# A change to a kernel

A Trainium2 kernel in Tile. Each change is traced through the code before it is run; then its result is given, and at the end why.

## The inputs

From the reference program:

~~~python
D_MODEL = 1024
BATCH = 1
SEQ = 2048
DEPTH = 1
DEC_BATCH = 8
DEC_SEQ = 8
PAST_LEN = 16384
PAGE_SIZE = 128
D_MIX = 2 * D_MODEL
W_POOL = D_MIX // 2
W_LRU = D_MIX - W_POOL
POOL_WINDOWS = (2, 4, 8, 16)
N_POOL_GROUPS = 4
POOL_GROUP = W_POOL // N_POOL_GROUPS
POOL_BUF = 15
LRU_HEADS = 8
LRU_HEAD_DIM = W_LRU // LRU_HEADS
CONV_WIDTH = 4
CONV_BUF = CONV_WIDTH - 1
LRU_C = 8.0
NORM_EPS = 1e-6
D_IN = 2 * W_POOL + 2 * W_LRU
kernel_name = "hymba_pool_rglru_decoder_step"
_drawn_inputs = setup_inputs
def setup_inputs(seed: int = 0) -> dict:
    key = jax.random.key(seed)
    ks = jax.random.split(key, 20)
    f32 = jnp.float32
    a0 = jax.random.uniform(ks[15], (DEPTH, W_LRU), f32, 0.9, 0.999)
    a_base = a0 ** (1.0 / LRU_C)
    return {
        "x_prompt": jax.random.normal(ks[0], (BATCH, SEQ, D_MODEL), f32),
        "x_sample": jax.random.normal(ks[1], (DEC_BATCH, DEC_SEQ, D_MODEL), f32),
        "state_pool": jax.random.normal(ks[2], (DEPTH, DEC_BATCH, POOL_BUF, W_POOL), f32),
        "state_conv": jax.random.normal(ks[3], (DEPTH, DEC_BATCH, CONV_BUF, W_LRU), f32),
        "state_lru": 0.5 * jax.random.normal(ks[4], (DEPTH, DEC_BATCH, W_LRU), f32),
        "norm_pre": 1.0 + 0.1 * jax.random.normal(ks[5], (DEPTH, D_MODEL), f32),
        "norm_post": 1.0 + 0.1 * jax.random.normal(ks[6], (DEPTH, D_MODEL), f32),
        "w_in": jax.random.normal(ks[7], (DEPTH, D_MODEL, D_IN), f32) * D_MODEL ** -0.5,
        "pool_w": jax.random.normal(ks[8], (DEPTH, N_POOL_GROUPS, POOL_GROUP, POOL_GROUP), f32) * POOL_GROUP ** -0.5,
        "pool_scale": 1.0 + 0.1 * jax.random.normal(ks[9], (DEPTH, W_POOL), f32),
        "conv_w": jax.random.normal(ks[10], (DEPTH, CONV_WIDTH, W_LRU), f32) * CONV_WIDTH ** -0.5,
        "conv_b": 0.02 * jax.random.normal(ks[11], (DEPTH, W_LRU), f32),
        "lru_wa": jax.random.normal(ks[12], (DEPTH, LRU_HEADS, LRU_HEAD_DIM, LRU_HEAD_DIM), f32) * LRU_HEAD_DIM ** -0.5,
        "lru_ba": 0.02 * jax.random.normal(ks[13], (DEPTH, W_LRU), f32),
        "lru_wx": jax.random.normal(ks[14], (DEPTH, LRU_HEADS, LRU_HEAD_DIM, LRU_HEAD_DIM), f32) * LRU_HEAD_DIM ** -0.5,
        "lru_bx": 0.02 * jax.random.normal(ks[16], (DEPTH, W_LRU), f32),
        "lru_lam": jnp.log(a_base) - jnp.log1p(-a_base),
        "w_out": jax.random.normal(ks[17], (DEPTH, D_MIX, D_MODEL), f32) * D_MIX ** -0.5,
    }
def setup_inputs(seed=0):
    import zlib
    import numpy as np
    out = dict(_drawn_inputs(seed))
    spreads = {}
    factors = {'lru_ba': 8.0, 'lru_bx': 7.673}
    for name, (base, spread) in spreads.items():
        noise = np.random.default_rng([zlib.crc32(name.encode()), seed]).standard_normal(out[name].shape)
        drawn = base * np.exp(spread * noise) if base else spread * noise
        out[name] = __import__('jax').numpy.asarray(drawn.astype(out[name].dtype))
    for name, factor in factors.items():
        out[name] = (out[name] * factor).astype(out[name].dtype)
    return out
~~~

## The kernel

This version passes the check below. Parts that the changes do not touch are left out, as marked.

~~~python
import math
from contextlib import ExitStack
import numpy as np
import concourse.bass as bass
import concourse.tile as tile
from concourse import mybir
from concourse._compat import with_exitstack
F32 = mybir.dt.float32
F32R = mybir.dt.float32r
I32 = mybir.dt.int32
AF = mybir.ActivationFunctionType
ALU = mybir.AluOpType
P = 128
D = 1024
KT = D // P
T_P = 2048
N_S, S_S = 8, 8
T_ALL = T_P + N_S * S_S
CW = 426
CHUNKS = [(s, min(s + CW, T_ALL)) for s in range(0, T_ALL, CW)]
NCH = len(CHUNKS)
LAST = NCH - 1
XO = 16
XR = [(s - (XO if e == T_ALL else 0), e) for s, e in CHUNKS]
assert all(b - a <= CW for a, b in XR)
PW = T_P - CHUNKS[LAST][0]
PB = 15
CB = 3
SP_ST = PB + S_S
SC_ST = CB + S_S
W_LRU_LAST = PW + N_S * SC_ST
TW = max(PB + CW, W_LRU_LAST, 512)
EW = max(PB + CW, PB + PW + N_S * SP_ST, 512)
NG = 4
WINDOWS = (2, 4, 8, 16)
NH = 8
NBLK = 16
EPS = 1e-6
LOG2E = 1.4426950408889634
LN2_HI = 0.693359375
LN2_LO = -2.12194440e-4
ROUND = 12582912.0
PIECE = 512
C_SCALE, C_CW, C_CB, C_BA, C_BX, C_LAM, C_NP = 0, 8, 40, 48, 56, 64, 72
N_PAR = 80
WIN_LATE = (3,)
T3, T1, T2, T4 = range(4)
# ... lines 48 to 56 stand in the diff
N_TT = (T_ALL + P - 1) // P
@with_exitstack
def hymba_kernel(
    ctx: ExitStack,
    tc: tile.TileContext,
    xt: bass.AP,
    x: bass.AP,
    w_in: bass.AP,
    w_pair: bass.AP,
    w_pt: bass.AP,
    pool_w: bass.AP,
    lru_w: bass.AP,
    w_out: bass.AP,
    par: bass.AP,
    norm_post: bass.AP,
    st_pool: bass.AP,
    st_conv: bass.AP,
    st_lru: bass.AP,
    y: bass.AP,
    o_pool: bass.AP,
    o_conv: bass.AP,
    o_lru: bass.AP,
):
    nc = tc.nc
    sb = ctx.enter_context(tc.tile_pool(name="sb", bufs=1))
    ps = ctx.enter_context(tc.tile_pool(name="ps", bufs=4, space=bass.MemoryType.PSUM))
    def t_tile(name, dtype=F32):
        return sb.tile([P, TW], dtype, tag="t", bufs=T_BUFS, name=name)
    def e_tile(name):
        return sb.tile([P, EW], F32, tag="e", bufs=E_BUFS, name=name)
    def raw_tile(name):
        return sb.tile([P, 512], F32, tag="raw", bufs=RAW_BUFS, name=name)
    def half_tile(name, dtype=F32R):
        return sb.tile([P, 2, 4 * P], dtype, tag="whl", bufs=8, name=name)
    def z_psum(name):
        return ps.tile([P, 512], F32, tag="z", bufs=4, name=name)
    def s_psum(name):
        return ps.tile([P, 512], F32, tag="s", bufs=4, name=name)
    def split(hi, lo, src, hi_eng, lo_eng):
        if hi_eng is nc.scalar:
            hi_eng.copy(out=hi, in_=src)
        else:
            hi_eng.tensor_copy(out=hi, in_=src)
# ... lines 100 to 120 left out
    def softplus4():
        lam = parT[:, C_LAM:C_LAM + NH]
        V = nc.vector
# ... lines 124 to 126 left out
        V.tensor_scalar(out=m, in0=lam, scalar1=-1.0, scalar2=0.0, op0=ALU.mult, op1=ALU.max)
        V.scalar_tensor_tensor(out=z, in0=lam, scalar=-1.0, in1=lam, op0=ALU.mult, op1=ALU.max)
        V.tensor_scalar(out=n, in0=z, scalar1=LOG2E, scalar2=126.0, op0=ALU.mult, op1=ALU.min)
        V.tensor_scalar(out=n, in0=n, scalar1=ROUND, scalar2=-ROUND, op0=ALU.add, op1=ALU.add)
        V.scalar_tensor_tensor(out=r, in0=n, scalar=LN2_HI, in1=z, op0=ALU.mult, op1=ALU.subtract)
        V.scalar_tensor_tensor(out=r, in0=n, scalar=LN2_LO, in1=r, op0=ALU.mult, op1=ALU.add)
        V.tensor_scalar(out=r, in0=r, scalar1=-1.0, scalar2=None, op0=ALU.max)
        V.tensor_scalar(out=q, in0=r, scalar1=1.0 / math.factorial(8), scalar2=None, op0=ALU.mult)
        for i in range(7, 0, -1):
            V.scalar_tensor_tensor(out=q, in0=q, scalar=1.0 / math.factorial(i), in1=r, op0=ALU.add, op1=ALU.mult)
        V.tensor_scalar(out=n, in0=n, scalar1=-1.0, scalar2=127.0, op0=ALU.mult, op1=ALU.add)
        V.tensor_copy(out=n8, in_=n)
        V.tensor_scalar(out=n8, in0=n8, scalar1=23, scalar2=None, op0=ALU.logical_shift_left)
        V.scalar_tensor_tensor(out=e, in0=q, scalar=1.0, in1=n8.bitcast(F32), op0=ALU.add, op1=ALU.mult)
        V.tensor_scalar(out=q, in0=e, scalar1=2.0, scalar2=None, op0=ALU.add)
        V.reciprocal(out=q, in_=q)
        V.tensor_tensor(out=e, in0=e, in1=q, op=ALU.mult)
        V.tensor_tensor(out=r, in0=e, in1=e, op=ALU.mult)
        V.tensor_scalar(out=q, in0=r, scalar1=1.0 / 15, scalar2=None, op0=ALU.mult)
        for i in range(6, 0, -1):
            V.scalar_tensor_tensor(out=q, in0=q, scalar=1.0 / (2 * i + 1), in1=r, op0=ALU.add, op1=ALU.mult)
        V.scalar_tensor_tensor(out=q, in0=q, scalar=1.0, in1=e, op0=ALU.add, op1=ALU.mult)
        V.scalar_tensor_tensor(out=q, in0=q, scalar=2.0, in1=m, op0=ALU.mult, op1=ALU.add)
        V.tensor_scalar(out=lam4, in0=q, scalar1=4.0, scalar2=None, op0=ALU.mult)
    mixed = tc.dram_tile([P, NBLK, T_ALL], F32, name="mixed")
    def load_w(blk):
        t = []
        for h in range(2):
            r = raw_tile(f"wr{blk}_{h}")
            nc.sync.dma_start(out=r, in_=w_in[blk, :, 512 * h:512 * (h + 1)])
            t.append(half_tile(f"w{blk}_{h}"))
            split(t[h][:, 0, :], t[h][:, 1, :], r, nc.scalar, nc.gpsimd)
        return t
    def load_small(src, n, name):
        r = raw_tile(name + "r")
        nc.sync.dma_start(out=r[:, :n], in_=src)
        return split_small(r, n, name)
    def split_small(r, n, name):
        t = sb.tile([P, 2, 512], F32R, tag="sw", bufs=1, name=name)
        split(t[:, 0, :n], t[:, 1, :n], r[:, :n], nc.scalar, nc.gpsimd)
        return t
    wtd = tc.dram_tile([P, 4, KT, PIECE], F32, name="wtd")
    s2d = tc.dram_tile([P, N_PAIR, 2, PIECE], F32, name="s2d")
    def tp_tile(name):
        return sb.tile([P, 512], F32, tag="tp", bufs=4, name=name)
    def half_slot(name, dtype):
        return sb.tile([P, KT * CW], dtype, tag="xn", bufs=2 * NCH, name=name)
    xn = [None] * NCH
    xraw = [None] * NCH
    def load_x(c, k0, k1):
        lo, hi = XR[c]
        W = hi - lo
        if xraw[c] is None:
            xraw[c] = half_slot(f"xr{c}", F32)
        dst = xraw[c][:, k0 * W:k1 * W].rearrange("p (k t) -> p k t", t=W)
        return nc.sync.dma_start(out=dst, in_=xt[:, k0:k1, lo:hi])
    def x_part(c, k):
        lo, hi = XR[c]
        W = hi - lo
        if xraw[c] is not None:
            return xraw[c][:, k * W:(k + 1) * W]
        t = raw_tile(f"x{c}_{k}")[:, :W]
        nc.sync.dma_start(out=t, in_=xt[:, k, lo:hi])
        return t
    tok = sb.tile([P, 3, N_TT], F32, name="tok")
    nc.vector.memset(tok, 1.0)
    rs = sb.tile([P, 2, N_TT], F32R, name="rs")
    tok_box = {}
    def load_tok(i, slot, pos):
        lo, hi = i * P, min((i + 1) * P, T_ALL)
        t = tok_box[i] = slot[:hi - lo, pos * D:(pos + 1) * D]
        nc.sync.dma_start(out=t, in_=x[lo:hi, :])
# ... lines 199 to 204 stand in the diff
        V.tensor_scalar(out=ms, in0=ms, scalar1=1.0 / D, scalar2=EPS, op0=ALU.mult, op1=ALU.add)
        nc.scalar.activation(out=r, in_=ms, func=AF.Ln)
        nc.scalar.activation(out=r, in_=r, func=AF.Exp, scale=-0.5)
        V.tensor_tensor(out=u, in0=ms, in1=r, op=ALU.mult)
        V.scalar_tensor_tensor(out=u, in0=u, scalar=-0.5, in1=r, op0=ALU.mult, op1=ALU.mult)
        V.scalar_tensor_tensor(out=r, in0=u, scalar=1.5, in1=r, op0=ALU.add, op1=ALU.mult)
        V.tensor_copy(out=rs[:, 0, i0:i1], in_=r)
        V.tensor_tensor(out=rs[:, 1, i0:i1], in0=r, in1=rs[:, 0, i0:i1].bitcast(F32), op=ALU.subtract)
    def r_parts(c):
        lo, hi = XR[c]
        for i in range(lo // P, (hi - 1) // P + 1):
            n = min(P, T_ALL - i * P)
            yield i, n, max(lo, i * P), min(hi, i * P + n)
    def r_rows(c):
        lo, hi = XR[c]
        R = s_psum(f"r{c}")[:, :hi - lo]
        for i, n, a, b in r_parts(c):
            for h in range(2):
# ... lines 223 to 229 stand in the diff
        los = []
        def lo():
# ... lines 232 to 238 stand in the diff
            n = 1 if xraw[c] is None or (c == 1 and k < 2) else 2
            if n == 1 or k % 2:
                k0 = k + 1 - n
                if n == 2:
                    src = xraw[c][:, k0 * W:(k + 1) * W]
                p = slice(k0 * W, (k + 1) * W)
                nc.scalar.copy(out=xn[c][0][:, p], in_=src)
                lo()
                los.append((p, src))
                for j in squares.get(k, ()):
                    tok_square(j)
                    if j in reload:
                        i, slot, pos = reload[j]
                        load_tok(i, slots[slot], pos)
        lo()
        return last
    def lo_part(c, p, src, eng):
        eng.tensor_tensor(out=xn[c][1][:, p], in0=src, in1=xn[c][0][:, p].bitcast(F32), op=ALU.subtract)
    def w_k(w, k):
        if len(w) == 2:
            return (w[k // 4][:, i, (k % 4) * P:(k % 4 + 1) * P] for i in range(2))
        o = k % 2 * 256 + w[4] * P
        return (w[k // 2][:, i, o:o + P] for i in range(2))
    def z_k(out, w, c, k, ext=False):
        W = XR[c][1] - XR[c][0]
        o = 0 if ext or c < LAST else XO
        wh, wl = w_k(w, k)
        xh, xl = (xn[c][i][:, k * W + o:(k + 1) * W] for i in range(2))
        nc.tensor.matmul(out, lhsT=wh, rhs=xh, start=(k == 0), stop=False)
        nc.tensor.matmul(out, lhsT=wh, rhs=xl, start=False, stop=False)
        nc.tensor.matmul(out, lhsT=wl, rhs=xh, start=False, stop=(k == KT - 1))
    def z_matmul(w, c, name, ext=False):
        lo, hi = XR[c] if ext else CHUNKS[c]
        out = z_psum(name)[:, :hi - lo]
        for k in range(KT):
            z_k(out, w, c, k, ext)
        return out
    def mm3(out, terms):
        n = len(terms)
        for i, (wh, wl, ah, al) in enumerate(terms):
            nc.tensor.matmul(out, lhsT=wh, rhs=ah, start=(i == 0), stop=False)
            nc.tensor.matmul(out, lhsT=wh, rhs=al, start=False, stop=False)
            nc.tensor.matmul(out, lhsT=wl, rhs=ah, start=False, stop=(i == n - 1))
# ... lines 282 to 284 left out
        return sb.tile([P, 16], F32, tag="hist", bufs=4, name=name)
    def pool_evac(blk, j, c, Z, hist, rs):
# ... lines 287 to 290 left out
        elif hist is not None:
# ... lines 292 to 294 left out
        elif c < LAST:
# ... lines 296 to 314 left out
    def pool_window(blk, g, c, E):
# ... lines 316 to 319 left out
        while sh < w:
            dst = (t_tile if g == 0 and c < LAST else e_tile)(f"s{blk}_{c}_{sh}")
            last = 2 * sh == w
            first = PB if last else 2 * sh - 1
            nc.vector.tensor_tensor(
                out=dst[:, first:L], in0=src[:, first:L], in1=src[:, first - sh:L - sh], op=ALU.add
# ... lines 326 to 357 left out
    def pool_mm(g, c, ds, sgs, pw):
        Ys = []
        for j in range(2):
# ... lines 361 to 364 left out
            Ys.append(Y)
        return Ys
    def pool_out(g, c, sgs, Ys):
        lo, hi = CHUNKS[c]
        for j in range(2):
# ... lines 370 to 372 left out
            stores.append(nc.sync.dma_start(out=mixed[:, blk, lo:hi], in_=sgs[j]))
# ... lines 374 to 379 left out
        l = sb.tile([P, 512], F32R, tag="raw", bufs=RAW_BUFS, name=f"wtl{g}_{q}")
# ... lines 381 to 393 left out
    def w_combos():
        for k in range(KT):
            r = {}
            for i, j in ((0, 0), (1, 1), (0, 1), (1, 0)):
                r[i, j] = tp_tile(f"wo{k}_{i}{j}")
# ... lines 399 to 416 left out
    def pool_direct(g, c, ds, sgs):
        lo, hi = CHUNKS[c]
        for j in range(2):
# ... lines 420 to 422 left out
            stores.append(nc.sync.dma_start(out=mixed[:, blk, lo:hi], in_=sgs[j]))
    def pool_tail(g, c, ds, sgs, pw):
        pool_out(g, c, sgs, pool_mm(g, c, ds, sgs, pw))
    def conv_stage(b, c, U, hist):
# ... lines 427 to 443 left out
        xs = e_tile(f"xs{b}_{c}")[:, :n]
        nc.scalar.activation(
            out=xs, in_=U if c < LAST else E[:, CB:CB + n], func=AF.Identity,
            scale=col(C_CW + 8 * CB, b), bias=col(C_CB, b))
        for k in range(CB):
            nc.vector.scalar_tensor_tensor(
                out=xs, in0=E[:, k:k + n], scalar=col(C_CW + 8 * k, b), in1=xs, op0=ALU.mult, op1=ALU.add)
# ... lines 451 to 458 left out
        return nh, xs
    def conv_split(b, c, xs):
        n = xs.shape[-1]
        xh = t_tile(f"xh{b}_{c}", F32R)[:, :n]
        xl = t_tile(f"xl{b}_{c}", F32R)[:, :n]
        split(xh, xl, xs, nc.scalar, nc.gpsimd)
        return xh, xl
    def gate_matmuls(b, c, xh, xl):
        lw = lws[:, :, 256 * (b % 2):256 * (b % 2) + 256]
        n = xh.shape[-1]
        R = s_psum(f"r{b}_{c}")[:, :n]
        I = s_psum(f"i{b}_{c}")[:, :n]
# ... lines 471 to 473 left out
    def lru_gates(b, c, xs, R, I):
        n = xs.shape[-1]
# ... lines 476 to 482 left out
        nc.gpsimd.tensor_tensor(out=gi, in0=gi, in1=xs, op=ALU.mult)
        return r, gi, v
    def lru_scan(b, c, r, gi, v, prev_h):
# ... lines 486 to 494 left out
        nc.vector.tensor_tensor_scan(
            out=h, data0=v, data1=gi, initial=0.0 if c == 0 else prev_h, op0=ALU.mult, op1=ALU.add)
# ... lines 497 to 502 left out
        lo, hi = CHUNKS[c]
# ... lines 504 to 508 left out
            nc.gpsimd.tensor_copy(
                out=ol[:, b, 1:].rearrange("p (s t) -> p s t", t=1), in_=seq8(h, PW, SC_ST, SC_ST - 1, 1))
            nc.gpsimd.tensor_tensor(out=sg[:, :PW], in0=sg[:, :PW], in1=h[:, :PW], op=ALU.mult)
            s3 = sg[:, PW:W].rearrange("p (s t) -> p s t", t=S_S)
            nc.gpsimd.tensor_tensor(out=s3, in0=s3, in1=seq8(h, PW, SC_ST, CB, S_S), op=ALU.mult)
    def lru_store(s):
        b, c = STEPS[s]
        lo, hi = CHUNKS[c]
        nc.sync.dma_start(out=mixed[:, 8 + b, lo:hi], in_=S[s]["sg"])
    V, G, A = nc.vector, nc.gpsimd, nc.scalar
    wA, wB = ([half_tile(f"w{n}{q}") for q in range(4)] for n in "AB")
    wraw = [[raw_tile(f"wr{i}{q}") if (i + q) % 2 == 0 else tp_tile(f"wr{i}{q}") for q in range(4)] for i in range(2)]
    def load_wq(i, q, eng=nc.sync):
        eng.dma_start(out=wraw[i][q], in_=w_pair[i, q])
    def wq_hi(i, q, eng):
        (eng.copy if eng is A else eng.tensor_copy)(out=(wA, wB)[i][q][:, 0, :], in_=wraw[i][q])
    def wq_lo(i, q, eng):
        w = (wA, wB)[i][q]
        eng.tensor_tensor(out=w[:, 1, :], in0=wraw[i][q], in1=w[:, 0, :].bitcast(F32), op=ALU.subtract)
    def x_hi(k):
        A.activation(out=xn[0][0][:, k * CW:(k + 1) * CW], in_=x_part(0, k), func=AF.Copy, scale=col(C_NP, k))
    def x_lo(k):
        p = slice(k * CW, (k + 1) * CW)
        V.scalar_tensor_tensor(out=xn[0][1][:, p], in0=x_part(0, k), scalar=col(C_NP, k),
                               in1=xn[0][0][:, p].bitcast(F32), op0=ALU.mult, op1=ALU.subtract)
    xn[0] = half_slot("xh0", F32R), half_slot("xl0", F32R)
    slots = [half_slot(f"tok{i}", F32) for i in range(3)]
    r0 = sb.tile([P, LATE], F32, tag="late", bufs=1, name="r0")[:, :CW]
    Z0 = [z_psum(n)[:, :CW] for n in ("v0_0", "v1_0", "g0_0", "g1_0")]
    prevE0, ds0 = [None, None], []
    with tc.manual_schedule():
        nc.sync.dma_start(out=parT, in_=par)
        load_x(0, 0, 1)
        load_wq(0, 0)
        load_x(0, 1, 2)
        load_wq(1, 0)
        for q in range(1, 4):
            if q == 3:
                for i in (3, 4):
                    load_tok(i, slots[0], i % 3)
            for k in range(2 * q, 2 * q + 2):
                load_x(0, k, k + 1)
            load_wq(0, q)
            if q == 3:
# ... lines 553 to 561 stand in the diff
            for _ in range(n):
                nc.tensor.matmul(warm, lhsT=ones, rhs=ones, start=True, stop=True)
        ones_mm(N_WARM)
        x_hi(0)
        wq_hi(0, 0, V)
        x_lo(0)
        wq_lo(0, 0, V)
        x_hi(1)
        x_lo(1)
        wq_hi(1, 0, A)
        wq_lo(1, 0, V)
        for q in range(1, 4):
            if q == 3:
                tok_square(3)
                tok_square(4)
            for k in range(2 * q, 2 * q + 2):
                x_hi(k)
                x_lo(k)
            wq_hi(0, q, V)
            wq_lo(0, q, V)
            if q == 3:
                tok_square(5)
                tok_square(6)
            wq_hi(1, q, A if q < 3 else V)
            wq_lo(1, q, V)
# ... lines 587 to 593 stand in the diff
            for i in range(2):
                for k in range(2 * q, 2 * q + 2):
                    if n == R1_AT:
                        r1 = r_rows(1)
                    for j in range(2):
                        z_k(Z0[2 * i + j], (wA, wB)[i] + [j], 0, k)
# ... lines 600 to 607 stand in the diff
            R0 = r_rows(0)
            A.copy(out=r0, in_=R0)
            for j in range(2):
                E, prevE0[j] = pool_evac(j, j, 0, Z0[j], None, r0)
                Es.append(E)
            for j in range(2):
                V.tensor_tensor(out=sgs0[j], in0=Z0[2 + j], in1=r0, op=ALU.mult)
        pend = (0, 0, ds0, sgs0, pw0)
        todo_silu = [(sg, sg) for sg in sgs0]
        prev = prevE0
        LO_ENGS = {2: [V], 3: [V, G, V, G], 4: [V, G]}
        for c in range(1, NCH):
            n = c + 1 if c < LAST else None
            W = CHUNKS[c][1] - CHUNKS[c][0]
            Z = [(s_psum if c == 1 else z_psum)(f"v{j}_{c}")[:, :W] for j in range(2)]
            E, ds, sgs = [None, None], [], []
            def evac(j):
                E[j], prev[j] = pool_evac(j, j, c, Z[j], prev[j], None)
            def gate(j, at=None, then=None, ps_tile=z_psum):
                Zg = ps_tile(f"g{j}_{c}")[:, :W]
                for k in range(KT):
                    if k == at:
                        then()
                    z_k(Zg, wB + [j], c, k)
                sgs.append(t_tile(f"sg{j}_{c}")[:, :W])
                return sgs[j], Zg
            def silus():
                for sg, Zg in todo_silu:
                    A.activation(out=sg, in_=Zg, func=AF.Silu)
            if c == 1:
                for k in range(KT):
                    for j in range(2):
                        z_k(Z[j], wA + [j], c, k)
# ... lines 641 to 656 stand in the diff
            else:
                for k in range(KT):
                    z_k(Z[0], wA + [0], c, k)
                    if k == R_AT and n:
# ... lines 661 to 683 stand in the diff
            pool_out(0, c - 1, pend[3], Ys)
            if c == LAST:
                Ys = pool_mm(0, c, ds, sgs, pw0)
                pw = load_pw(1)
                hr = [fold_load(1, 0)]
            if c > 1:
# ... lines 690 to 696 stand in the diff
                pool_out(0, c, sgs, Ys)
            pend = (0, c, ds, sgs, pw0)
    for q in range(1, 4):
        fold_q(1, q, pw)
    for j in range(2):
        load_in(wB[2 * j:2 * j + 2], 10 + j)
    combos = w_combos()
    for g in range(1, NG):
        prevE = [None, None]
        for c in range(NCH):
            with tc.issue_after(stores[-1].ins):
                for _ in range(3):
                    next(combos, None)
            W = CHUNKS[c][1] - CHUNKS[c][0]
            ds, sgs = [], []
            def values():
                for j in range(2):
                    blk = 2 * g + j
                    Z = z_matmul(wA[2 * j:2 * j + 2] if c == LAST else wA + [j], c, f"v{blk}_{c}", c == LAST)
                    if c == LAST and g + 1 == NG:
                        wv.append(load_w(16 + 8 * j))
                    E, prevE[j] = pool_evac(blk, j, c, Z, prevE[j], None)
                    ds.append(pool_window(blk, g, c, E))
            def gate_blocks(js=(0, 1)):
                for j in js:
                    blk = 2 * g + j
                    Z = z_matmul(wB[2 * j:2 * j + 2], c, f"g{blk}_{c}")
                    if c == LAST and g + 1 < NG:
                        load_in(wB[2 * j:2 * j + 2], blk + 10)
                    sg = t_tile(f"sg{blk}_{c}")[:, :W]
                    nc.scalar.activation(out=sg, in_=Z, func=AF.Silu)
                    sgs.append(sg)
            if c == 0 and g > 1:
                pool_tail(*pend)
                pw = load_pw(g)
                for j in range(2):
                    gate_blocks((j,))
                    for q in range(2 * j, 2 * j + 2):
                        fold_q(g, q, pw)
                values()
            else:
                wv = []
                values()
# ... lines 740 to 755 left out
    with tc.issue_after(last.ins):
        softplus4()
    TILES = [(s, min(s + P, T_ALL)) for s in range(0, T_ALL, P)]
    SHORT = len(TILES) - 1
    def w_job(blk, h, box):
# ... lines 761 to 764 left out
        def work(r, lo_eng):
            t = half_tile(f"w{blk}_{h}")
            box.setdefault(blk, []).append(t)
# ... lines 768 to 780 left out
    for b in range(NH):
        js = [[], [], [], [], []]
        if b == 0:
            js[0].append(gate_w_job(0))
        if b + 1 < NH:
            js[0].append(gate_w_job(b + 1))
            js[1].append(w_job(17 + b, 0, w_box))
            js[2].append(w_job(17 + b, 1, w_box))
# ... lines 789 to 791 left out
    def run_jobs(js, engs):
        rs = [j[0]() for j in js]
        for i, (j, r) in enumerate(zip(js, rs)):
            j[1](r, engs[i % len(engs)])
    wslots, acc_t = {}, []
    def region(r, k, i):
        p = r * KT + k
# ... lines 799 to 819 left out
    def acc(i):
        while len(acc_t) <= i:
            j = len(acc_t)
            if j < 2 * ACC_SLOT:
# ... lines 824 to 826 left out
                acc_t.append(acc_slot[0][:, o:o + PIECE])
            else:
                acc_t.append(t_tile(f"ac{j}")[:, :PIECE])
        return acc_t[i]
    ACC_SLOT = KT * CW // PIECE
    acc_slot = [None]
    def stage(name, e):
        return (raw_tile, tp_tile)[e](name)
    def load_a(i, q, e):
        lo, hi = TILES[i]
# ... lines 837 to 841 left out
        return sb.tile([P, 2, 512], dtype, tag="fg", bufs=1, name=name)
# ... lines 843 to 848 left out
    def product(bank, a, r, start, stop, c0=0, c1=PIECE):
        for k in range(KT):
            ah, al = (a[k // 4][:, i, (k % 4) * P:(k % 4 + 1) * P] for i in range(2))
            wh, wl = (region(r, k, i)[:, c0:c1] for i in range(2))
            out = bank[:, c0:c1]
            nc.tensor.matmul(out, lhsT=ah, rhs=wh, start=start and k == 0, stop=False)
            nc.tensor.matmul(out, lhsT=ah, rhs=wl, start=False, stop=False)
            nc.tensor.matmul(out, lhsT=al, rhs=wh, start=False, stop=stop and k == KT - 1)
    def product_short(bank, a, r):
        for k in range(KT):
            ah = a[k // 4][:, (k % 4) * P:(k % 4 + 1) * P]
            for i in range(2):
                nc.tensor.matmul(bank, lhsT=ah, rhs=region(r, k, i), start=(k == 0 and i == 0),
                                 stop=(k == KT - 1 and i == 1))
    A = {}
    raws = {}
    bank = {}
    n_bank = [0]
    def new_bank(name):
        n_bank[0] += 1
        return (z_psum, s_psum)[n_bank[0] % 2](name)
# ... lines 870 to 875 left out
    def prep_s3(g):
        A["p7", g] = []
        for e in range(2):
            r11, r21 = raws["b", g][e]
            tt(r21, r11, r21)
            A["p7", g].append(split_a(f"s3_{g}_{e}", r21))
    def p1_mm(g):
        bank["a", g] = new_bank(f"p1_{g}")
        product(bank["a", g], A["p1", g], 0, True, True)
    def p1_out(g):
        nc.scalar.copy(out=acc(g), in_=bank["a", g])
    def p1(g):
        p1_mm(g)
        p1_out(g)
    def p7(g):
        b = new_bank(f"p7_{g}")
        product(b, A["p7", g], 1, True, True)
        tt(acc(N_PAIR + g), b, acc(g), ALU.add)
    def short_a(q):
        lo, hi = TILES[SHORT]
        n = hi - lo
        ts = []
        for e in range(2):
            t = t_tile(f"as{q}_{e}", F32R)[:, :PIECE]
            ts.append(t)
            r = stage(f"as{q}_{e}", e).rearrange("p (b t) -> p b t", t=P)[:, :, :n]
            b0 = 8 * q + 4 * e
            nc.sync.dma_start(out=r, in_=mixed[:, b0:b0 + 4, lo:hi])
            h3 = t.rearrange("p (b t) -> p b t", t=P)
            split(h3[:, :, :n], h3[:, :, n:2 * n], r, nc.scalar, nc.vector)
        return ts
    rr = {}
    def load_2(g):
        for q, i, key in ((0, 2 * g, "x"), (0, 2 * g + 1, "y"), (1, 2 * g + 1, "z")):
            rr[key, g] = [load_a(i, q, e) for e in range(2)]
    def prep_s2(g):
        A["p6", g] = []
        for e in range(2):
            x1, y1, z1 = (rr[key, g][e] for key in "xyz")
            tt(y1, y1, z1, ALU.add)
            tt(x1, y1, x1)
            A["p6", g].append(split_a(f"s2_{g}_{e}", x1))
            nc.sync.dma_start(out=s2d[:, g, e, :], in_=x1)
    def prep_22(g):
        A["p4", g] = [split_a(f"a22_{g}_{e}", rr["z", g][e]) for e in range(2)]
    def prep_s1(g):
        A["p5", g] = [split_a(f"s1_{g}_{e}", rr["y", g][e]) for e in range(2)]
    def p6(g):
        b = new_bank(f"p6_{g}")
        product(b, A["p6", g], 2, True, True)
        tt(acc(2 * N_PAIR + g % 2), b, acc(g), ALU.add)
        tt(acc(N_PAIR + g), b, acc(N_PAIR + g), ALU.add)
    def p4(g):
# ... lines 929 to 934 stand in the diff
        lo, hi = TILES[i]
        xs = []
        for h in range(2):
            xr = e_tile(f"xr{i}_{h}")[:hi - lo, :PIECE]
            nc.sync.dma_start(out=xr, in_=x[lo:hi, h * PIECE:(h + 1) * PIECE])
            xs.append(xr)
        return xs
    def square(o, junk, st, g):
        nc.scalar.activation(out=junk, in_=o, func=AF.Square, accum_out=st[:, g:g + 1])
    def rsqrt_cols(st, n_sq):
        V = nc.vector
        ms, r, u = st[:, 5:6], st[:, 6:7], st[:, 7:8]
        V.tensor_scalar(out=ms, in0=st[:, 0:1], scalar1=1.0 / D, scalar2=EPS, op0=ALU.mult, op1=ALU.add)
        for g in range(1, n_sq):
            V.scalar_tensor_tensor(out=ms, in0=st[:, g:g + 1], scalar=1.0 / D, in1=ms, op0=ALU.mult, op1=ALU.add)
        nc.scalar.activation(out=r, in_=ms, func=AF.Sqrt)
        V.tensor_scalar(out=u, in0=ms, scalar1=-0.5, scalar2=None, op0=ALU.mult)
        V.reciprocal(out=r, in_=r)
        V.tensor_scalar(out=u, in0=u, scalar1=r, scalar2=r, op0=ALU.mult, op1=ALU.mult)
        V.tensor_scalar(out=r, in0=u, scalar1=1.5, scalar2=r, op0=ALU.add, op1=ALU.mult)
        return r
    def finish(i, os, r, xs):
        lo, hi = TILES[i]
        n = hi - lo
        add_eng = nc.vector if i == 2 * N_PAIR - 4 else nc.gpsimd
        for h in range(2):
            nc.vector.scalar_tensor_tensor(
# ... lines 962 to 980 stand in the diff
        for e in range(2):
            r = stage(f"s2r{g}_{e}", e)
            nc.sync.dma_start(out=r, in_=s2d[:, g, e, :])
            rr["s", g].append(r)
    def prep_12(g):
        A["p2", g] = [split_a(f"a12_{g}_{e}", rr["w", g][e]) for e in range(2)]
    def prep_s4(g):
        A["p3", g] = []
        for e in range(2):
            s2 = rr["s", g][e]
            tt(s2, rr["w", g][e], s2)
            A["p3", g].append(split_a(f"s4_{g}_{e}", s2))
    R21, R22 = 2, 1
    def p2(g):
        b = bank["d", g] = new_bank(f"p2_{g}")
        product(b, A["p2", g], R21, True, True)
        tt(acc(g), b, acc(g), ALU.add)
    def p3(g):
        b = bank["e", g] = new_bank(f"p3_{g}")
        product(b, A["p3", g], R22, True, True)
        i = 2 * g
        xs = load_res(i)
        st = stats(i)
        c11, c12 = acc(g), acc(N_PAIR + g)
        square(c11, bank["d", g], st, 0)
        tt(c12, b, c12, ALU.add)
        square(c12, b, st, 1)
        finish(i, [c11, c12], rsqrt_cols(st, 2), xs)
    def p3_last(g):
        V = nc.vector
        i = 2 * g
        lo, hi = TILES[i]
        H = PIECE // 2
        xs = load_res(i)
        st = stats(i)
        bs = [new_bank(f"p3_{g}_{h}") for h in range(2)]
        c11, c12 = acc(g), acc(N_PAIR + g)
        square(c11, bank["d", g], st, 0)
        ys = [raw_tile(f"y{i}_{h}") for h in range(2)]
        def gain(h, a, o):
            tt(ys[h][:, a], o, gp[:, h * PIECE + a.start:h * PIECE + a.stop], ALU.mult)
        gain(0, slice(0, PIECE), c11)
        halves = [slice(h * H, (h + 1) * H) for h in range(2)]
        for h, a in enumerate(halves):
            product(bs[h], A["p3", g], R22, True, True, a.start, a.stop)
        for h, a in enumerate(halves):
            tt(c12[:, a], bs[h][:, a], c12[:, a], ALU.add)
            square(c12[:, a], bs[h][:, a], st, 1 + h)
            if h == 0:
                gain(1, a, c12[:, a])
        ms = rsqrt_cols
        r = rsqrt_cols(st, 3)
        gain(1, halves[1], c12[:, halves[1]])
        for h in range(2):
            V.scalar_tensor_tensor(out=ys[h], in0=ys[h], scalar=r, in1=xs[h], op0=ALU.mult, op1=ALU.add)
            nc.sync.dma_start(out=y[lo:hi, h * PIECE:(h + 1) * PIECE], in_=ys[h])
    S_ = {}
    def short_1():
        S_["fg"] = fg_tile("fg", F32)
        b = new_bank("s1")
        product_short(b, S_["a1"], 0)
        nc.scalar.copy(out=S_["fg"][:, 0, :], in_=b)
    def short_2():
        b = new_bank("s2")
        product_short(b, S_["a1"], 0)
        f, g = (S_["fg"][:, i, :] for i in range(2))
        tt(g, b, f, ALU.add)
    def short_3(h):
        b = new_bank(f"s3{h}")
        product_short(b, S_["a2"], (R21, R22)[h])
        f = S_["fg"][:, h, :]
        tt(f, b, f, ALU.add)
    def short_out():
        lo, hi = TILES[SHORT]
        n = hi - lo
        xs = load_res(SHORT)
        st = stats(SHORT, n)
        os = []
        for h in range(2):
# ... lines 1060 to 1062 left out
            tt(f[:n, :], f[:n, :], dn[:n, :], ALU.add)
            square(f[:n, :], dn[:n, :], st, h)
            os.append(f[:n, :])
        finish(SHORT, os, rsqrt_cols(st, 2), xs)
    early_w = {1: (0, 1, 2), 2: (3, 4), 3: (5, 6), 4: (7,)}
    held = []
    def early(c, part):
# ... lines 1070 to 1073 left out
        elif part == 1:
            for k, src in held:
                w_split(0, k, src)
        elif c == 3:
            prep_11(0, fg_tile)
        elif c == 4:
# ... lines 1080 to 1089 left out
    def gate_sg(s):
# ... lines 1091 to 1093 left out
        nc.scalar.activation(out=sg, in_=S[s]["G"], func=AF.Sigmoid)
        S[s]["sg"] = sg
    def gate_sg_mul(s):
        nc.vector.tensor_tensor(out=S[s]["sg"], in0=S[s]["sg"], in1=S[s]["G"], op=ALU.mult)
# ... lines 1098 to 1100 left out
    def gates(s):
        b, c = STEPS[s]
        t = S[s]
        R, I = gate_matmuls(b, c, *t["x"])
        t["rgv"] = lru_gates(b, c, t["xs"], R, I)
    lws = None
    V, G = nc.vector, nc.gpsimd
# ... lines 1108 to 1110 left out
    with tc.manual_schedule():
        for s, (b, c) in enumerate(STEPS):
# ... lines 1113 to 1135 left out
            t["nh_u"], t["xs"] = conv_stage(b, c, U, S[s - 1]["nh_u"] if c else None)
# ... lines 1137 to 1139 left out
            t["x"] = conv_split(b, c, t["xs"])
            t["G"] = z_matmul(w_box[24 + b], c, f"lg{b}_{c}")
# ... lines 1142 to 1154 left out
        tail_scan(n - 3)
        gate_sg(n - 1)
        gate_sg_mul(n - 1)
        tail_out(n - 3)
        lru_store(n - 3)
        prep_11(2)
        load_11(4)
        recip(n - 1)
        p1_out(0)
        prep_11(3)
        for k in range(2):
            w_split(1, k, t3[k])
        t3 += [w_load(T3, k) for k in range(2, 4)]
        p1_mm(2)
        tail_scan(n - 2)
        tail_out(n - 2)
        lru_store(n - 2)
        sqrt(n - 1)
        p1_out(1)
        prep_11(4)
        load_s3(0)
        p1_mm(3)
        tail_scan(n - 1)
        tail_out(n - 1)
        for k in range(2, 4):
            w_split(1, k, t3[k])
        t3 += [w_load(T3, k) for k in range(4, 6)]
        prep_s3(0)
        p1_out(2)
        lru_store(n - 1)
        p1_mm(4)
        for k in range(4, 6):
            w_split(1, k, t3[k])
        load_region(1, T3, 6, 8)
        p1_out(3)
    gp = sb.tile([P, D], F32, tag="sw", bufs=1, name="gp")
    nc.sync.dma_start(out=gp, in_=norm_post)
    nc.sync.dma_start(out=o_conv, in_=oc)
    nc.sync.dma_start(out=o_lru, in_=ol)
    p1_out(4)
    order = [("p7", 0)]
    for g in range(5, N_PAIR):
        order += [("p1", g), ("p7", g - 4)]
# ... lines 1198 to 1204 stand in the diff
            for h in (g, g + 1):
                order += [("p6", h), ("p4", h), ("p5", h)]
                preps += [("p6", h), ("p4", h), ("p5", h)]
    tail = [("p2", 0), ("p2", 1), ("p3", 0)]
    for g in range(2, N_PAIR):
        tail += [("p2", g), ("p3", g - 1)]
    tail[-2:] = tail[:-3:-1]
    tail.append(("p3", N_PAIR - 1))
    order += tail
    preps += tail
    prep = {"p1": prep_11, "p7": prep_s3, "p6": prep_s2, "p4": prep_22, "p5": prep_s1, "p2": prep_12, "p3": prep_s4}
    mms = {"p1": p1, "p7": p7, "p6": p6, "p4": p4, "p5": p5, "p2": p2, "p3": p3}
    n_prep = 0
    loads = {"p1": load_11, "p7": load_s3, "p6": load_2, "p2": load_4}
    for i, (n, g) in enumerate(order):
        while n_prep < len(preps) and n_prep - i < 3:
            kind, pg = preps[n_prep]
            if kind in loads:
                loads[kind](pg)
            prep[kind](pg)
            n_prep += 1
        if (n, g) == ("p3", N_PAIR - 1):
            p3_last(g)
        else:
            mms[n](g)
        if (n, g) == ("p7", 0):
            S_["a1"] = short_a(0)
            load_region(2, T2, 0, 4)
        elif (n, g) == ("p7", 1):
            short_1()
            load_region(2, T2, 4, 8)
        elif (n, g) == ("p1", N_PAIR - 1):
            load_region(0, T1, 0, 8)
        elif (n, g) == ("p7", N_PAIR - 1):
            load_region(1, T4, 0, 8)
        elif (n, g) == ("p6", 0):
            short_2()
        elif (n, g) == ("p5", N_PAIR - 1):
            S_["a2"] = short_a(1)
        elif (n, g) == ("p6", N_PAIR - 1):
            load_region(2, "b21", 0, 8)
        elif (n, g) == ("p4", N_PAIR - 1):
            load_region(1, "b22", 0, 8)
        elif (n, g) == ("p3", 0):
# ... lines 1249 to 1254 left out
_OUTS = [
    ((T_ALL, D), "float32"),
# ... lines 1257 to 1260 left out
def _lay_out(inp):
    f = {k: np.asarray(v) for k, v in inp.items()}
    x = np.concatenate([f["x_prompt"].reshape(T_P, D), f["x_sample"].reshape(N_S * S_S, D)], axis=0)
    xt = x.T.reshape(KT, P, T_ALL).transpose(1, 0, 2)
    w_in = f["w_in"][0].reshape(KT, P, 32, P).transpose(2, 1, 0, 3).reshape(32, P, KT * P)
# ... lines 1266 to 1281 left out
def kernel(**inputs):
# ... lines 1283 to 1287 left out
    for name, a in _lay_out(inputs).items():
        a = np.ascontiguousarray(a)
        arrays[f"in_{name}"] = a
        args.append(nc.dram_tensor(f"in_{name}", a.shape, mybir.dt.from_np(a.dtype), kind="ExternalInput").ap())
    for i, (shape, dtype) in enumerate(_OUTS):
        args.append(nc.dram_tensor(f"out_{i}", shape, mybir.dt.from_np(np.dtype(dtype)), kind="ExternalOutput").ap())
# ... lines 1294 to 1305 left out
~~~

## The check

Each version is built for the chip and then run in the instruction-level simulator with its race detector on. The run must end, and the outputs must be finite and agree with the reference within bounds. A version can fail by a data race, a semaphore race, a deadlock, NaN or inf, wrong values, a read of memory that it has not written, or a refusal by the build. The simulator fills memory that was never written with NaN and refuses most reads of bytes that still belong to an earlier tile. Tile gives a tile its slot at its first write; tiles of one tag take their slots in the order in which the code first writes them, while other ready work may be reordered; a deadlock over slots is found when the kernel is built. The race detector takes semaphore waits and drains, with what follows from them, as order. Queue order serves between TensorE's matmuls and transposes, except in the row-tile case below; on another engine it does not order a compute instruction's write after an earlier compute instruction's read, whatever the distance. It also counts as data races, when nothing orders them, two engines on one PSUM bank and 32-partition quadrant, reads included; two matmuls from different row tiles of one tiling mode into one bank and quadrant; and two Pool instructions in which different Q7 cores both read or both write the same 16 partitions, the cores being counted from each operand's start partition. A wait on an engine's compute instruction covers its earlier compute instructions. Most reads of SBUF or PSUM bytes last written under another tensor's name are refused, padding included.

## Change 1, to the kernel above

~~~diff
--- before.py
+++ after.py
@@ -48,9 +48,9 @@
 PER_SLOT = KT * CW // (2 * PIECE)
 N_PAIR = T_P // (2 * P)
 LATE = 544
-R1_AT = 15
-R0_AT = 2
-R2_AT = 4
+R1_AT = 13
+R0_AT = 1
+R2_AT = 0
 N_WARM = 8
 N_FILL = 2
 R_AT = 7
@@ -199,6 +199,16 @@
     def tok_square(i):
         t = tok_box[i]
         nc.scalar.activation(out=t, in_=t, func=AF.Square, accum_out=tok[:t.shape[0], 0, i:i + 1])
+    def load_tok_halves(i):
+        lo, hi = i * P, min((i + 1) * P, T_ALL)
+        tok_box[i] = []
+        for h in range(2):
+            t = tp_tile(f"tok{i}_{h}")[:hi - lo]
+            nc.sync.dma_start(out=t, in_=x[lo:hi, 512 * h:512 * (h + 1)])
+            tok_box[i].append(t)
+    def tok_square_halves(i):
+        for h, t in enumerate(tok_box[i]):
+            nc.scalar.activation(out=t, in_=t, func=AF.Square, accum_out=tok[:t.shape[0], h, i:i + 1])
     def tok_rsqrt(i0, i1):
         V = nc.vector
         ms, u, r = (tok[:, i, i0:i1] for i in range(3))
@@ -223,7 +233,7 @@
                 nc.tensor.matmul(R[:, a - lo:b - lo], lhsT=rs[:n, h, i:i + 1].to_broadcast([n, P]),
                                  rhs=ident[:n, a - i * P:b - i * P], start=h == 0, stop=h == 1)
         return R
-    def normalise(c, r, lo_engs, squares={}, reload={}):
+    def normalise(c, r, lo_engs, squares={}, reload={}, ks=range(KT)):
         W = XR[c][1] - XR[c][0]
         if xn[c] is None:
             xn[c] = half_slot(f"xh{c}", F32R), half_slot(f"xl{c}", F32R)
@@ -232,7 +242,7 @@
             if los:
                 p, src = los.pop(0)
                 lo_part(c, p, src, lo_engs[p.start // W * len(lo_engs) // KT])
-        for k in range(KT):
+        for k in ks:
             src = x_part(c, k)
             last = nc.vector.scalar_tensor_tensor(
                 out=src, in0=src, scalar=col(C_NP, k), in1=r, op0=ALU.mult, op1=ALU.mult)
@@ -553,9 +563,10 @@
                 load_tok(5, slots[0], 2)
                 load_tok(6, slots[1], 0)
             load_wq(1, q)
-        for k in range(0, KT, 2):
-            load_x(1, k, k + 2)
+        load_x(1, 0, 2)
         for n, i in enumerate((0, 1, 2, 7, 8)):
+            if n < 3:
+                load_x(1, 2 * n + 2, 2 * n + 4)
             load_tok(i, slots[(n + 4) // 3], (n + 4) % 3)
         warm = s_psum("warm")[:, :P]
         def ones_mm(n):
@@ -587,7 +598,6 @@
         load_tok(9, slots[1], 0)
         pw0r = raw_tile("pw0r")
         nc.sync.dma_start(out=pw0r, in_=pool_w[0])
-        load_x(2, 0, 8)
         tok_rsqrt(3, 7)
         n = 0
         for q in range(4):
@@ -600,8 +610,18 @@
                     if n < 2:
                         ones_mm(N_FILL)
                     n += 1
-        normalise(1, r1, [V], {1: (0,), 3: (1,), 5: (2,), 7: (7,)}, {0: (10, 1, 1), 1: (11, 1, 2), 2: (12, 2, 0)})
+        tok_square(0)
+        load_tok(10, slots[1], 1)
+        normalise(1, r1, [V], {1: (1,), 3: (2,), 5: (7,), 7: (8,)}, {1: (11, 1, 2), 2: (12, 2, 0)})
+        load_x(2, 0, 8)
+        load_tok(13, slots[2], 1)
+        load_tok(14, slots[2], 2)
         tok_rsqrt(0, 3)
+        tok_square(9)
+        tok_rsqrt(7, 10)
+        for i in (15, 16):
+            load_tok_halves(i)
+        load_x(3, 0, KT)
         pw0 = split_small(pw0r, 512, "pw0")
         Es, sgs0 = [], [t_tile(f"sg{j}_0")[:, :CW] for j in range(2)]
         def first_evac():
@@ -641,16 +661,10 @@
                 Zg = [gate(0, R0_AT, first_evac, s_psum)]
                 for j in range(2):
                     evac(j)
-                load_tok(13, slots[2], 1)
-                for i in range(8, 10):
-                    tok_square(i)
-                load_tok(14, slots[2], 2)
-                load_x(3, 0, KT)
-                tok_rsqrt(7, 10)
                 tok_square(10)
+                tok_square(11)
                 for j in range(2):
                     ds0.append(pool_window(j, 0, 0, Es[j]))
-                tok_square(11)
                 r2 = []
                 Zg.append(gate(1, R2_AT, lambda: r2.append(r_rows(2))))
                 r = r2[0]
@@ -661,23 +675,25 @@
                         r = r_rows(n)
                 evac(0)
                 silus()
-                if c == 2:
-                    for i in range(14, 17):
-                        tok_square(i)
-                    tok_rsqrt(14, 17)
+                if c == 3:
+                    normalise(0, r0, [G], ks=range(4, 6))
                 if n and c not in WIN_LATE:
                     ds.append(pool_window(0, 0, c, E[0]))
                 for k in range(KT):
                     z_k(Z[1], wA + [1], c, k)
                 evac(1)
+                if c == 3:
+                    normalise(0, r0, [G], ks=range(6, KT))
             Ys = pool_mm(*pend)
             if c > 1:
                 Zg = [gate(0)]
             if n:
-                last = normalise(n, r, LO_ENGS[n], {1: (12,), 3: (13,)} if c == 1 else {},
-                                 {12: (15, 2, 0), 13: (16, 2, 1)})
+                last = normalise(n, r, LO_ENGS[n], {1: (12,), 3: (13,), 5: (14,)} if c == 1 else {})
             if c == 1:
-                tok_rsqrt(10, 14)
+                for i in (15, 16):
+                    tok_square_halves(i)
+                V.tensor_tensor(out=tok[:, 0, 15:17], in0=tok[:, 0, 15:17], in1=tok[:, 1, 15:17], op=ALU.add)
+                tok_rsqrt(10, 17)
                 silus()
             while len(ds) < 2:
                 ds.append(pool_window(len(ds), 0, c, E[len(ds)]))
@@ -690,7 +706,7 @@
                 Zg.append(gate(1))
             todo_silu = Zg
             if c == 2:
-                normalise(0, r0, [G])
+                normalise(0, r0, [G], ks=range(0, 4))
             if c == LAST:
                 silus()
                 fold_mm(1, 0, hr[0], pw)
@@ -929,6 +945,8 @@
         b = bank["c", g] = new_bank(f"p4_{g}")
         product(b, A["p4", g], 1, True, True)
         tt(acc(2 * N_PAIR + 2 + g % 2), b, acc(N_PAIR + g), ALU.add)
+        if g in FIVE_AHEAD:
+            p45_out(g)
     def stats(i, n=P):
         return sb.tile([P, 8], F32, tag="st", bufs=3, name=f"st{i}")[:n]
     def load_res(i):
@@ -962,19 +980,24 @@
                 out=os[h], in0=os[h], scalar=r, in1=gp[:n, h * PIECE:(h + 1) * PIECE], op0=ALU.mult, op1=ALU.mult)
             tt(xs[h], os[h], xs[h], ALU.add, add_eng)
             nc.sync.dma_start(out=y[lo:hi, h * PIECE:(h + 1) * PIECE], in_=xs[h])
+    FIVE_AHEAD = (0, 1)
     def p5(g):
-        b = new_bank(f"p5_{g}")
+        b = bank["f", g] = new_bank(f"p5_{g}")
         product(b, A["p5", g], 0, True, True)
         i = 2 * g + 1
-        xs = load_res(i)
-        st = stats(i)
+        rr["res", g] = load_res(i)
+        rr["st", g] = stats(i)
+        if g not in FIVE_AHEAD:
+            p45_out(g)
+    def p45_out(g):
+        b, st = bank["f", g], rr["st", g]
         u2, c21, c22 = (acc(2 * N_PAIR + j) for j in (g % 2, 2 + g % 2, 4))
         u3 = acc(N_PAIR + g)
         square(c21, bank["c", g], st, 0)
         tt(c22, b, u3, ALU.add)
         tt(u3, b, u2, ALU.add)
         square(c22, b, st, 1)
-        finish(i, [c21, c22], rsqrt_cols(st, 2), xs)
+        finish(2 * g + 1, [c21, c22], rsqrt_cols(st, 2), rr["res", g])
     def load_4(g):
         rr["w", g] = [load_a(2 * g, 1, e) for e in range(2)]
         rr["s", g] = []
@@ -1198,7 +1221,10 @@
     order += [("p7", g) for g in range(N_PAIR - 4, N_PAIR)]
     preps = [("p1", 5), ("p7", 1)] + order[3:]
     for g in range(0, N_PAIR, 2):
-        if g in (0, N_PAIR - 2):
+        if g == 0:
+            order += [("p6", 0), ("p6", 1), ("p5", 0), ("p4", 0), ("p5", 1), ("p4", 1)]
+            preps += [("p6", 0), ("p5", 0), ("p6", 1), ("p4", 0), ("p5", 1), ("p4", 1)]
+        elif g == N_PAIR - 2:
             order += [("p6", g), ("p6", g + 1), ("p4", g), ("p5", g), ("p4", g + 1), ("p5", g + 1)]
             preps += [("p6", g), ("p4", g), ("p6", g + 1), ("p5", g), ("p4", g + 1), ("p5", g + 1)]
         else:
~~~

### Trace

1. Hunks in order.
 - Constants: `R1_AT` 15→13, `R0_AT` 2→1, `R2_AT` 4→0. These set when `r_rows` matmuls enter the PE stream (PSUM tag `s`).
 - `load_tok_halves`/`tok_square_halves`: four `tp` tiles for tokens 15 and 16, sums into `tok` planes 0 and 1.
 - `normalise` gains `ks`.
 - Loads of chunk 1 are interleaved with token loads; `load_x(2,0,8)` moves after `normalise(1)`; `load_x(3)` moves earlier (tag `xn`).
 - Squares and reloads of tokens 0–2 and 7–14 are redistributed; `tok_rsqrt(10,14)` and `(14,17)` merge into `(10,17)`.
 - `normalise(0)` is split: k 0–3 in c=2, 4–5 and 6–7 in c=3 (`xr0`, `xh0`, `xl0`, `r0`).
 - `p5` runs before `p4` for pairs 0 and 1, with the outputs in `p45_out` (banks `c`, `f`, `acc`, `rr`). `order` and `preps` are permuted for g=0.

2. Is every token squared once, from its own data? The chunks are 0–426, 426–852, 852–1278, 1278–1704 and 1704–2112; N_TT=17.
 - Slot 0 holds 3,4,5. Slot 1 holds 6,0,1. Slot 2 holds 2,7,8, from `(n + 4) // 3`, `(n + 4) % 3`.
 - Token 9 replaces 6. `tok_square(0)` precedes `load_tok(10, slots[1], 1)`.
 - In `normalise(1)`, squares fire at k=1 (1), 3 (2), 5 (7) and 7 (8). Each k is odd, so `if n == 1 or k % 2` lets it through. The reloads put 11 at (1,2) and 12 at (2,0), each after its predecessor's square.
 - 13 and 14 go to (2,1) and (2,2) after squares 7 and 8.
 - `tok_square(9)`, then 10 and 11, then 12, 13, 14 at k=1,3,5 of `normalise(2)`, then 15 and 16 as halves. With 3–6 done earlier, all 17 are covered once.

3. Are `rs` columns ready before use?
 - `r_rows(1)` spans tiles 3–6: `tok_rsqrt(3, 7)` is emitted before the matmul loop, so n=13 instead of 15 is still after it.
 - `r_rows(0)` spans 0–3: `tok_rsqrt(0, 3)` precedes.
 - `r_rows(2)` spans 6–9: `tok_rsqrt(7, 10)` now stands before `pw0`, hence before `gate(1, R2_AT...)`.
 - `r_rows(3)` spans 9–13 and `r_rows(4)` 13–16: `tok_rsqrt(10, 17)` is in c=1, before R_AT of c=2.

4. Do the halves read anything unset or clobber `u`? `accum_out=tok[:t.shape[0], h, i:i + 1]` uses plane 1, columns 15–16. Plane 1 is `u`, but earlier calls write only columns 0–9. The add into plane 0 is emitted before `tok_rsqrt(10, 17)` writes `u` there. Its V write of `u` follows A's Ln and Exp, which depend on `ms`, which depends on the add; the read of plane 1 is therefore ordered before the write. Token 16 has 64 rows; the other partitions hold memset 1.0, add to 2.0, and stay finite. DMAs fill `x[lo:hi, 512*h:...]` into the same [:64] rows that are squared.

5. Tag `tp` has 4 buffers. The four halves then fill the tag exactly. Their readers are in c=1. The printed later users are the weight combinations and the tail, all afterwards. No cycle in printed code.

6. Tag `xn` has 10 buffers. First writes: xr0, tok0, tok1, xr1, tok2, xh0, xl0, xh1, xl1, xr2: ten.
 - xr3 takes tok0, free since square 5.
 - xh2 and xl2 take xr1 (done after `normalise(1)`) and tok1 (done after square 11, emitted before `normalise(2)`).
 - xh3 and xl3 take tok2 (done after square 14) and xr2.
 - xh4 and xl4 need xr3 and xr0. xr0 now lives into c=3. Is that too late? `normalise(0, r0, [G], ks=range(6, KT))` follows `evac(1)` and precedes `last = normalise(n, ...)` in the same trip. The slot comes free from instructions already ahead, so no deadlock.

7. Is `xn[0]` normalised exactly once? ks 0–3, 4–5 and 6–7 are disjoint, and each starts even, so the pair copy at odd k has both members scaled. `los` is local and the final `lo()` drains it. `p.start // W * 1 // 8` gives 0. The `Z0` matmuls on the old contents are long emitted; the next reader is g=1, c=0. Operands of G are SBUF only.

8. `r0` has tag `late`, one buffer, and now lives into c=3. Could another `late` tile be first written in between? The sharers are in left-out lines. The width 544 equals 192+64+216+72, the sizes of conv state, LRU state and their two outputs, which belong to the LRU phase; this is an inference, and the printed lines show no conflict.

9. PSUM tag `s`: warm, r1, v0_1, v1_1 fill it. g0_1 takes warm (last used at n=1). R0 takes r1 once `normalise(1)` ends, and that needs no later PE work. r2 takes R0's bank after `A.copy(out=r0, in_=R0)`. With R2_AT=0 `then()` runs before the first `z_k` of g1_1, so r2 precedes g1_1, which is in tag `z` and waits for Z0 evacuations that depend only on earlier PE work. With R0_AT=1 only k=0 of g0_1 precedes; its accumulation is in another bank, so the interposed `start` clears nothing of it. By the Trainium skill's PSUM page, a first-matmul flag clears bits of its own bank only.

10. `p4`/`p5` arithmetic. Old order: c21 = p4+u3, c22 = p5+u3, u3 = p5+u2. New, g=0: `p5(0)` leaves its product in bank `f`; `p4(0)` reads `acc(N_PAIR + g)` into c21, then `p45_out` reads u3 and only then overwrites it. The values are equal. For g≥2 `p4` still precedes, and `p5` calls `p45_out` itself. `FIVE_AHEAD` is bound before any call. u2 of pair 0 is acc(16), next written by `p6(2)`, after. One `f` bank at a time is held across one `p4` bank; eight buffers suffice.

11. Prep pipeline: at index i, everything to order[i+3] is prepped. The permuted preps are p6 0, p5 0, p6 1, p4 0, p5 1, p4 1. With `p6 0` at k: at k−2 prepped p6 0 and p5 0; at k−1 p6 1; at k p4 0; at k+1 p5 1; at k+2 p4 1. Each use finds its operand ready and four pairs are alive at most, as elsewhere in the loop. `split_a`'s body is left out.
 - Staging: `load_2(0)` takes 3 raw and 3 `tp`. `prep_s2(0)` ends x, `prep_s1(0)` ends y, z remains; `load_2(1)` takes 3 more `tp`: 4 of 4. Formerly y remained instead of z; same count. `prep_s1` uses y after `prep_s2` formed y+z, and `prep_22` reads an unmodified z.
 - Regions: p5 reads region 0, loaded after `("p1", 7)`; p4 reads region 1, loaded after `("p7", 7)`; both precede. `load_res` and `stats` are consumed in the next product, before `p5(1)` takes more.

12. Weighing: no fault was found. The riskiest new access is keeping `xr0` and `r0` into c=3; it closes by `ks=range(6, KT)` standing before the chunk-4 `normalise`. The remaining doubt is left-out users of `late` and `tp`. The forecast is a pass.

Verdict before the run: it passes the check (chance of passing: 86 in 100).

### Result

The version passed the check.

## Why change 1 passed

A near version deadlocked:

~~~text
DeadlockException: Deadlock detected!
Tile x4_4_945 (needed by I-946, InstDMACopy from kernel.py::189) is waiting for a slot of tag 'raw' of pool 'sb' (bufs=4); all of that tag's slots are held by x4_0_926, x4_1_930, x4_2_935, x4_3_940.
Tile xl4_925 (needed by I-934, InstTensorTensor from kernel.py::266) is waiting for a slot of tag 'xn' of pool 'sb' (bufs=10); all of that tag's slots are held by xh0_114, xh1_328, xh2_568, xh3_745, xh4_924, xl0_115, xl1_329, xl2_569, xl3_746, xr0_127.
If the tiles on a line above must be live at the same time, raise bufs= for their tag or give some of them another tag.
  line 1320, in kernel: with tile.TileContext(nc, schedule_with_timeline_sim=True) as tc:
~~~

From that version to this one:

~~~diff
--- before.py
+++ after.py
@@ -599,5 +599,4 @@
         pw0r = raw_tile("pw0r")
         nc.sync.dma_start(out=pw0r, in_=pool_w[0])
-        pw0 = split_small(pw0r, 512, "pw0")
         tok_rsqrt(3, 7)
         n = 0
@@ -624,4 +623,5 @@
             load_tok_halves(i)
         load_x(3, 0, KT)
+        pw0 = split_small(pw0r, 512, "pw0")
         Es, sgs0 = [], [t_tile(f"sg{j}_0")[:, :CW] for j in range(2)]
         def first_evac():
@@ -676,4 +676,6 @@
                 evac(0)
                 silus()
+                if c == 3:
+                    normalise(0, r0, [G], ks=range(4, 6))
                 if n and c not in WIN_LATE:
                     ds.append(pool_window(0, 0, c, E[0]))
@@ -682,5 +684,5 @@
                 evac(1)
                 if c == 3:
-                    normalise(0, r0, [G], ks=range(4, 6))
+                    normalise(0, r0, [G], ks=range(6, KT))
             Ys = pool_mm(*pend)
             if c > 1:
@@ -706,6 +708,4 @@
             if c == 2:
                 normalise(0, r0, [G], ks=range(0, 4))
-            if c == 3:
-                normalise(0, r0, [G], ks=range(6, KT))
             if c == LAST:
                 silus()
~~~

The place most easily broken is tag `xn` (bufs=10). `xh4` and `xl4` are first written in the `normalise(n, ...)` of the trip c=3, and the last slot they need is the one of `xr0`, which now lives on because `normalise(0, ...)` still reads it.

The near version emitted `normalise(0, r0, [G], ks=range(6, KT))` after that call. Its message shows the cycle. `xl4_925`, needed by I-934, waits on tag `xn`. The holders are `xh0` to `xh4`, `xl0` to `xl3`, and `xr0_127`, the only raw chunk among them. The last reads of `xr0` stood behind `normalise(4)`, inside `tc.manual_schedule()`.

The `raw` line is very likely the same stall. Chunk 4 has no `load_x`, so `x_part` stages each k in a `raw_tile`; four fill the tag. They are held because `lo_part` reads its source only when it can write `xl4`, so `x4_4_945` cannot load.

This version finishes k 4–5 after `silus()` and k 6–7 after `evac(1)`, both before `last = normalise(n, ...)`, so `xr0` is free in time. The rule, that a tile gets its slot at its first write and in code order, comes from the stated behaviour of Tile; the message supplies the holders.

The trace in hindsight. The forecast was right. Step 6 decided it: `xh4` and `xl4` need the slots of `xr3` and `xr0`, and the `ks=range(6, KT)` call stands before `last = normalise(n, ...)`. The near version's list of holders agrees with that count of ten. Step 6 did not follow the `raw` staging of chunk 4, which the message shows as the second half of the stall, but the same order closes it.

Step 8 (`late`, inferred from 192+64+216+72=544), part of step 5 (later `tp` users) and step 11 (`split_a`) rested on left-out lines. The pass settles those doubts for this build and the simulator run. It settles nothing about the chip.

To carry over. When a change defers the last reads of a tile in a full tag, list the tag's holders at the next first write, and check that those reads are emitted before it, above all inside a manual schedule.
